# A change to a kernel

A Trainium2 kernel in raw Bass. Each change is traced through the code before it is run; then its result is given, and at the end why.

## The inputs

From the reference program:

~~~python
D_MODEL = 1024
BATCH = 1
SEQ = 256
DEPTH = 2
GRID_W = 64
CTX_LEN = 256
MIX_WIDTH = D_MODEL
N_BRANCH = 3
EPS = 1e-6
ROPE_THETA = 10000.0
SSD_HEAD_DIM = 64
SSD_HEADS = MIX_WIDTH // SSD_HEAD_DIM
SSD_GROUPS = 4
SSD_HPG = SSD_HEADS // SSD_GROUPS
SSD_STATE = 128
SSD_CONV = 5
SSD_CHUNK = 128
SSD_CONV_DIM = MIX_WIDTH + 2 * SSD_GROUPS * SSD_STATE
SSD_PROJ = MIX_WIDTH + SSD_CONV_DIM + 2 * SSD_HEADS
RWKV_HEAD_DIM = 64
RWKV_HEADS = MIX_WIDTH // RWKV_HEAD_DIM
RWKV_DECAY_LORA = 64
RWKV_AAA_LORA = 64
RWKV_GATE_LORA = 128
RWKV_GN_EPS = 64e-5
RWKV_PROJ = 3 * MIX_WIDTH + RWKV_DECAY_LORA + RWKV_AAA_LORA + RWKV_GATE_LORA
RWKV_SPLITS = [MIX_WIDTH, 2 * MIX_WIDTH, 3 * MIX_WIDTH, 3 * MIX_WIDTH + RWKV_DECAY_LORA, 3 * MIX_WIDTH + RWKV_DECAY_LORA + RWKV_AAA_LORA]
NA_HEAD_DIM = 64
NA_HEADS = MIX_WIDTH // NA_HEAD_DIM
NA_ROWS = 8
NA_COLS = 16
NA_QBLK = 16
NA_PROJ = 3 * MIX_WIDTH
GATE_PROJ = N_BRANCH * D_MODEL
MOE_GROUPS = 4
MOE_EXPERTS_PER_GROUP = 4
~~~

The reference program's inputs, by name, type and shape:

~~~text
x: float32 [1, 256, 1024]
c: float32 [1, 1024]
ctx: float32 [1, 256, 1024]
c_ctx: float32 [1024]
w_mod: float32 [2, 1024, 6144]
b_mod: float32 [2, 6144]
norm1_w: float32 [2, 1024]
norm2_w: float32 [2, 1024]
w_in: float32 [2, 1024, 12576]
ssd_conv_w: float32 [2, 5, 2048]
ssd_conv_b: float32 [2, 2048]
ssd_dt_bias: float32 [2, 2, 16]
ssd_a_log: float32 [2, 2, 16]
ssd_d: float32 [2, 16]
ssd_norm_w: float32 [2, 1024]
rwkv_mu: float32 [2, 3328]
rwkv_w0: float32 [2, 2, 1024]
rwkv_w2: float32 [2, 2, 64, 1024]
rwkv_a0: float32 [2, 2, 1024]
rwkv_a2: float32 [2, 2, 64, 1024]
rwkv_g2: float32 [2, 128, 1024]
rwkv_k_k: float32 [2, 1024]
rwkv_k_a: float32 [2, 1024]
rwkv_r_k: float32 [2, 16, 64]
rwkv_ln_w: float32 [2, 1024]
rwkv_ln_b: float32 [2, 1024]
na_rpb: float32 [2, 16, 15, 31]
w_branch: float32 [2, 3, 1024, 1024]
w_out: float32 [2, 1024, 1024]
moe_w_group: float32 [2, 1024, 4]
moe_b_group: float32 [2, 4]
moe_w_expert: float32 [2, 1024, 16]
moe_b_expert: float32 [2, 16]
moe_w_gate: float32 [2, 16, 1024, 768]
moe_w_up: float32 [2, 16, 1024, 768]
moe_w_down: float32 [2, 16, 768, 1024]
final_norm_w: float32 [1024]
~~~

## The kernel

This version passes the check below. Parts that the changes do not touch are left out, as marked.

~~~python
from collections import namedtuple
from contextlib import ExitStack, contextmanager
import numpy as np
import concourse.bass as bass
from concourse import mybir
F32 = mybir.dt.float32
ALU = mybir.AluOpType
ACT = mybir.ActivationFunctionType
AX = mybir.AxisListType
P = 128
D = 1024
KT = D // P
LC = 256
TT = 512
NT = TT // P
# ... lines 16 to 36 left out
N_CONST = _layout([("ident", P), ("ones", P), ("headones", P), ("rope_perm", P), ("cos", 256),
                   ("sin", 256), ("up", P), ("strict", 2 * 64), ("inclusive", 2 * 64), ("eye64", 64),
# ... lines 39 to 51 left out
def constants():
# ... lines 53 to 77 left out
    before = (j[:, None] < j[None]).astype(np.float32)
# ... lines 79 to 82 left out
    put("inclusive", np.stack([m + both64 for m in strict], 1))
# ... lines 84 to 101 left out
        self.before = before
# ... lines 103 to 189 left out
def modulation(k):
    nc, l = k.nc, k.layer
    with ExitStack() as st:
        s = st.enter_context(phase(nc, "slab0 slab1 slab2 slab3 rows_part rows_done rows_in turned rows_free padded silu_c small rest vec "
                               "tokens square summed mean normed affine"))
        sc = st.enter_context(nc.sbuf_tensor(f"silu_c{l}", [P, KT, 32], F32))
# ... lines 196 to 226 left out
        def _(act):
# ... lines 228 to 238 left out
            for j in range(4):
# ... lines 240 to 242 left out
                nc.scalar.activation(rows[:, j % 2], k.bank[1 + j], ACT.Copy).then_inc(s.rows_in, 1)
# ... lines 244 to 432 left out
class ModAhead:
    def __init__(self, k, layer, blocks, ring, sums, turned, part, silu, selector, before=0):
        self.k, self.layer, self.first, self.n, self.ring, self.silu, self.selector = k, layer, blocks[0], len(blocks), ring, silu, selector
        self.acc, self.turned, self.tiles, self.before = sums, turned, KT * len(blocks), before
        self.RING = ring.shape[1]
        self.part = part.rearrange("p (c b n) -> p c b n", c=2, b=self.n)
# ... lines 439 to 444 left out
    def add(self, v, do, i, loaded, free):
# ... lines 446 to 456 left out
        if kt == KT - 1:
            for c in range(2):
                do.do(nc.vector.transpose(self.turned, self.acc[c]))
                do.do(nc.vector.tensor_reduce(self.part[:, c, b], self.turned.rearrange("p (n q) -> p n q", q=32), AX.X, ALU.add))
    def sums(self, bank):
        nc = self.k.nc
        for j in range(4):
            parts = self.part.rearrange("p c b (m j) -> p j (c b m)", j=4)[:, j]
# ... lines 465 to 478 left out
def residual_out(k, ws, s, t0, sq, shifts, parts, spare, const_sums):
# ... lines 480 to 483 left out
    banks = [b[:, t0:] for b in k.bank[0:4]]
# ... lines 485 to 515 left out
    def squares(act):
        nc.scalar.activation(const_sums[:, 0, 1, 0:1], const(k, "eps"), ACT.Sqrt)
        for m in range(KT):
            if 1 <= m <= nc_:
                for f in range(KT):
                    c = classes[m - 1]
                    nc.scalar.activation(shifts[m - 1][:, P * f:P * f + P], const(k, "ident"), ACT.Copy, scale=k.mod[:, 24 + f, c:c + 1])
# ... lines 523 to 527 left out
        tt = nc.vector.tensor_tensor
# ... lines 529 to 556 left out
def ssd_mix(k, xbc, wdt, par, y, t0):
# ... lines 558 to 563 left out
    with ExitStack() as st:
        s = st.enter_context(phase(nc, "logits act vec summed grown xturned xtok swapped sines cosines roped bturned btok masked rates segments powers products reads "
                                       "keyed weighted state0 state1 spread shares passed scaled added diagonal skipped " + STREAM + " padded taps taps_free"))
# ... lines 567 to 585 left out
        A, OFF, S, Y, CB = k.bank[0:2], k.bank[2], (k.bank[6], k.bank[3]), k.bank[4:6], k.bank[7]
# ... lines 587 to 605 left out
        def _(pe):
            mm, turn = nc.tensor.matmul, nc.tensor.transpose
            def states(g):
                pe.wait_ge(s.btok, g + 1)
                for c in range(3):
                    n = 3 * g + c
                    pe.wait_ge(s.keyed, n + 1)
                    if n >= 2:
                        pe.wait_ge(s.spread, n - 1)
# ... lines 615 to 617 left out
            def segments(u):
                g, t = units[u]
                pe.wait_ge(s.masked, u + 1)
# ... lines 621 to 630 left out
            def passed(u):
                g, t = units[u]
                pe.wait_ge(s.spread, 3 * g + 3)
# ... lines 634 to 742 left out
        def _(act):
# ... lines 744 to 750 left out
            def first_state(g):
                n = 3 * g
                act.wait_ge((s.state0, s.state1)[n % 2], n // 2 + 1)
                if g:
                    act.wait_ge(s.spread, n)
                if g >= 2:
                    act.wait_ge(s.passed, per * (g - 1))
                ac(H[:, g % 2, :, 0], S[n % 2].rearrange("p (d c) -> p d c", d=2), ACT.Copy).then_inc(s.spread, 1)
            def convolved(n):
# ... lines 760 to 762 left out
                ac(raw[:, n % 2, :, 2:2 + LC], three(k.bank[n % 4], 2), ACT.Copy).then_inc(s.padded, 1)
# ... lines 764 to 766 left out
            def take_x(j):
                half, t = j // 4, j % 4
                act.wait_ge(s.xturned, j + 1)
                ac(xtok[:, t, 512 * half:512 * half + 512], k.bank[(4 if half else 6) + j % 2], ACT.Copy).then_inc(s.xtok, 1)
            def take_b(g):
                act.wait_ge(s.bturned, g + 1)
                ac(btok[g].rearrange("p t n -> p (t n)"), k.bank[6 + g % 2], ACT.Copy).then_inc(s.btok, 1)
# ... lines 774 to 810 left out
        def _(pool):
# ... lines 812 to 817 left out
            def masked(u):
# ... lines 819 to 821 left out
                tt(mk[:, u % 2], tri.unsqueeze(2).to_broadcast([P, 2, 4, P]), da[:, :, t, heads(g)].unsqueeze(3).to_broadcast([P, 2, 4, P]), ALU.mult).then_inc(s.masked, 1)
# ... lines 823 to 828 left out
            for j in range(8):
                cosines(j)
                if j == 3:
                    pool.wait_ge(s.vec, 4)
                    masked(0)
                if j == 5:
                    masked(1)
            for u in range(NU):
                pool.wait_ge(s.xtok, 4 if units[u][0] < 2 else 8)
                shares(u)
                if u + 2 < NU:
                    masked(u + 2)
        @block.vector
        def _(v):
# ... lines 843 to 857 left out
            def spread(g):
                for c in range(1, 3):
                    n = 3 * g + c
                    v.wait_ge((s.state0, s.state1)[n % 2], n // 2 + 1)
                    v.wait_ge(s.spread, n)
                    if g >= 2 and c == 1:
                        v.wait_ge(s.passed, per * (g - 1))
                    into = H[:, g % 2, :, c].rearrange("p d (h c) -> p d h c", h=4)
                    do.do(tt(into, H[:, g % 2, :, c - 1].rearrange("p d (h c) -> p d h c", h=4),
                             exf[:, TOTAL, pair(c), heads(g)].unsqueeze(3).to_broadcast([P, 2, 4, 64]), ALU.mult))
                    tt(H[:, g % 2, :, c], H[:, g % 2, :, c], S[n % 2].rearrange("p (d c) -> p d c", d=2), ALU.add).then_inc(s.spread, 1)
# ... lines 869 to 958 left out
            spread(0)
            reads(0)
            for u in range(NU + 1):
# ... lines 962 to 971 left out
                if u < NU:
                    added(u)
                    if u % per == 1 and g + 1 < GROUPS:
                        spread(g + 1)
# ... lines 976 to 982 left out
def branch_streams(k, t0):
# ... lines 984 to 989 left out
    with ExitStack() as st:
        s = st.enter_context(phase(nc, "loaded0 loaded1 z_done silu_done multiplied square summed sum root scaled qk_done qk_out v_done v_out "
                                       "gate_done proj_done sig_done merged gate2_done proj2_done sig2_done product2 merged2 "
                                       "cleared bias0 bias1 added masked scores scored exped recip turned turned_out weighed saved spread rates "
# ... lines 994 to 998 left out
        sc, pt, part, mx = sb("sc", 4, TT), sb("pt", 4, NT, P), sb("part", 2, P), sb("mx", 4, 2)
# ... lines 1000 to 1017 left out
        S, T, Y = k.bank[0:4], k.bank[4:6], k.bank[6:8]
# ... lines 1019 to 1066 left out
        def _(pool):
# ... lines 1068 to 1072 left out
            mask = const(k, "namask").rearrange("p (o c) -> p o c", o=1).to_broadcast([P, 4, 256])
            for f in range(KT):
                pool.wait_ge((s.bias0, s.bias1)[f % 2], 128 * (f // 2 + 1))
                dst = bias[:, f % 2, :, LC:]
                nc.gpsimd.tensor_tensor(dst, dst, mask, ALU.add).then_inc(s.added, 1)
                pool.wait_ge(s.added, f + 1)
                nc.gpsimd.tensor_scalar(dst, dst, 8.0, None, ALU.mult).then_inc(s.masked, 1)
# ... lines 1080 to 1089 left out
        def _(pe):
# ... lines 1091 to 1148 left out
            def weigh(u):
# ... lines 1150 to 1152 left out
                nc.tensor.transpose(Y[u % 2][:, P:2 * P], rate[:, u % 2], const(k, "ident")).then_inc(s.spread, 1)
# ... lines 1154 to 1205 left out
        def _(act):
# ... lines 1207 to 1221 left out
            def queries_and_keys():
                for j in range(16):
                    act.wait_ge(s.qk_done, j + 1)
                    ac(qk[:, j, first[j // 8]:], k.bank[j % 4][:, first[j // 8]:], ACT.Copy).then_inc(s.qk_out, 1)
# ... lines 1226 to 1228 left out
            def values():
                for j in range(8):
                    act.wait_ge(s.v_done, j + 1)
                    ac(vtok[:, j % 4, 512 * (j // 4):512 * (j // 4) + 512], k.bank[j], ACT.Copy).then_inc(s.v_out, 1)
# ... lines 1233 to 1242 left out
            def turned(j):
# ... lines 1244 to 1247 left out
                ac(pt[:, j % 4].rearrange("p t c -> p (t c)")[:, 0:keys(q)], T[j % 2][:, 0:keys(q)], ACT.Copy).then_inc(s.turned_out, 1)
            def low_inputs():
                act.wait_ge(s.low_vec, 1)
                for j in range(2):
                    act.wait_ge(s.low_done, j + 1)
                    ac(raw[:, j, :, 1:1 + LC], three(T[j], 2), ACT.Copy).then_inc(s.low_raw, 1)
# ... lines 1254 to 1275 left out
        def _(v):
# ... lines 1277 to 1306 left out
            def score(j):
# ... lines 1308 to 1310 left out
                v.wait_ge(s.masked, f + 1)
# ... lines 1312 to 1317 left out
            def inverse_sum(j):
                v.wait_ge(s.exped, j + 1)
                u, h = j // 2, j % 2
                if u >= 2:
                    v.wait_ge(s.spread, u - 1)
                nc.vector.reciprocal(rate[:, u % 2, 64 * h:64 * h + 64], mx[:, j % 4, 1:2].to_broadcast([P, 64])).then_inc(s.recip, 1)
            def save(u):
                f, q = units[u]
                v.wait_ge(s.spread, u + 1)
# ... lines 1327 to 1329 left out
                nc.vector.tensor_copy(part[:, u % 2], Y[u % 2][:, P:2 * P]).then_inc(s.rates, 1)
                v.wait_ge(s.rates, u + 1)
                tt(y[:, f, P * q:P * q + P], Y[u % 2][:, 0:P], part[:, u % 2], ALU.mult).then_inc(s.saved, 1)
# ... lines 1333 to 1424 left out
def rwkv_heads(k, y, t0):
# ... lines 1426 to 1428 left out
    NC = 8
    LOOPED = TURNS - 2
    first_out = t0 // 64
    out_chunks = range(first_out, NC)
    segs = slice(t0 // LC, 2)
    with ExitStack() as st:
        s = st.enter_context(phase(nc, "w_in0 w_in1 w_in2 second_in dec low_in low_free passed proj rawin derived pcd mid shifted kfd wa wa_in gate gate_in kksq kkn "
                                       "normin invn sig less cen inner grown exps dsum feat rdec bonus_in bonus_d bvd bvr rpd "
                                       "tmade tok gdone nevac gevac masked comp small xin prod0 prod1 ev_a ev_v g1 g1in p2 p2a g3 g3in "
# ... lines 1438 to 1446 left out
        half, em, gg, fixed = sb("half", 2, NC), sb("em", 2, NC), sb("gg", 2, NC), sb("fixed", 2)
        ops = sb("ops", 2, 6, NC, 64)
        OFF64, IN_KEY, OUT_KEY, OUT, KEY, RATED = range(6)
        second_w3 = ops[:].rearrange("p h j c t -> p (h j c t)")[:, 0:3 * D].rearrange("p (j kt c) -> p j kt c", j=3, kt=KT)
        inverses = sb("inv", 2, 7, NC, 64)
        inv = [inverses[:, h] for h in range(2)]
        x16, u16 = sb("x16", PAD16), sb("u16", 64)
        ag, vt = sb("ag", 2, NC, 2, 64), sb("vt", 2, NC, 64)
        rp = sb("rp", 2, NC, 64)
# ... lines 1456 to 1462 left out
        spread = lambda ap, m=NC: one(ap).to_broadcast([P, m, 64])
# ... lines 1464 to 1470 left out
        GRAM_BANKS, OTHER_BANK = ((1, 2), (5, 6)), 3
        RATE_BANKS, GATE_BANK, NORM_BANK, GTV_BANKS, P2_BANKS = (4, 0), 4, 0, (4, 0), ((1, 2), (3, 6))
        MOVE_BANKS, N_BANKS, CHAIN_BANKS, Y_BANK, SUM_BANK = ((0, 1), (3, 4)), (2, 6), (0, 3), 4, 0
        in_pairs = lambda first: k.banks[:, 512 * first:512 * first + 1024].rearrange("p (c j t) -> p c j t", c=NC, j=2)
        gram_of, moves_of = ([in_pairs(first) for first, _ in pair] for pair in (GRAM_BANKS, MOVE_BANKS))
        def mask(name, swapped):
            return const(k, name)[:, 64 * swapped:64 * swapped + 64]
        def slot(h, name):
            return ops[:, h, OFF64] if name == "o64" else inv[h][:, SLOT[name]]
        flat = lambda h, name: slot(h, name).rearrange("p c t -> p (c t)")
        by_head = lambda ap: ap.rearrange("p (h c w) -> p h c w", h=2, c=NC)
        turned16 = lambda ap: ap.rearrange("p (m x j) -> p j x m", m=2 * NC, x=2)
# ... lines 1483 to 1494 left out
        wu = [inv[h][:, 0:2].rearrange("p a c t -> p (a c t)").rearrange("p (c t) -> p c t", c=NC) for h in range(2)]
# ... lines 1496 to 1547 left out
        def _(pe):
# ... lines 1549 to 1553 left out
            def hold(sem, count):
                pe.wait_ge(sem, count)
                pe.sem_inc(s.passed, 1)
# ... lines 1557 to 1572 left out
                mm(k.bank[GATE_BANK][:, 0:n], g2[:], low[:, 1, t0:], start=True, stop=True).then_inc(s.gate, 1)
                pe.wait_ge(s.gate, c(1, 1))
                pe.sem_inc(s.low_free, 1)
                pe.wait_ge(s.kksq, c(1, 1))
                mm(k.bank[NORM_BANK], const(k, "headones"), tmp, start=True, stop=True).then_inc(s.kkn, 1)
            def turns(banks, src, place, by=eye64):
                for c in range(NC):
                    for h, z in PAIRS:
                        cell(banks[h], place(h, z), 64 * c, 64, src(z)[H[h], chunk(c)], by[H[h]], True, s.tmade if c == NC - 1 else None)
            def key_turns(b, j):
                hold(s.dec, b(6, 2 * j + 2))
                if j:
                    hold(s.tok, b(8, 2))
                turns(KEY_BANKS[j], lambda z: bb[:, j, z], lambda h, z: z ^ h)
            def value_turns(b):
                hold(s.shifted, b(3, 2))
                turns(V_BANKS, lambda z: vv, lambda h, z: z, centre64)
            def left_turns(b):
                hold(s.dec, b(6, 6))
                hold(s.tok, b(8, 4))
                turns(LEFT_BANKS, lambda z: ce[:, z], lambda h, z: z)
            def gram_pair(b, j, part, free, done=None):
                for c in range(4 * part, 4 * part + 4):
                    for h, z in PAIRS:
                        if c == 4 * part and z == 0 and free:
                            hold(*free[h])
                        both = slice(1 if h and not j else 0, 2 if c >= first_out else 1)
                        if both.start == both.stop:
                            continue
                        m = mm(gram_of[h][H[z ^ h], c, both], bb[H[h], j, z, chunk(c)], cc[H[h], both, z, chunk(c)], start=True, stop=True, skip_group_check=True)
                        if done is not None and c % 4 == 3:
                            m.then_inc(done, 1)
            def gram_other(b):
                for c in range(NC):
                    for z in range(2):
# ... lines 1608 to 1614 stand in the diff
                if g:
                    _, a, v = AFTER[g - 1]
                    hold(s.ev_a, b(N_EV_A, a))
# ... lines 1618 to 1624 stand in the diff
                        hold(s.xin, b(4, 4))
                        hold(s.small, b(BLOCK_STEPS, BLOCK_STEPS))
                    if (g, i) == (1, 2):
                        hold(s.bvd, b(1, 1))
                    for c in range(NC):
                        for h, left, right, _, cross, _, bank in products:
                            for q in range(2):
                                cell(bank, q ^ cross, 64 * c, 64, slot(h, left)[H[q], c], slot(h, right)[H[q], c], True,
                                     (s.prod0, s.prod1)[h] if c == NC - 1 else None)
                    if i == 0 and filler:
# ... lines 1635 to 1641 stand in the diff
                            cell(GTV_BANKS[h], q ^ h, 64 * c, 64, ops[H[q], h, IN_KEY, c], vt[H[q], h, c], True, s.g1 if c == NC - 1 else None)
            def apply_inverse(b):
                hold(s.g1in, b(2, 2))
                _, a, v = AFTER[-1]
                hold(s.ev_a, b(N_EV_A, a))
                hold(s.ev_v, b(N_EV_V, v))
                for c in range(NC):
                    for h in range(2):
                        for q in range(2):
                            cell(P2_BANKS[h][c // 4], q ^ h, 128 * (c % 4), 128, slot(h, "X")[H[q], c],
# ... lines 1652 to 1657 stand in the diff
                    both = slice(0 if c >= first_out else 1, 2)
                    for h, z in PAIRS:
                        q = H[z ^ h]
                        m = mm(moves_of[z][H[h], c, both], wu[h][q, c, 0:64], ops[q, h, OUT:KEY + 1][:, both, c], start=True, stop=True, skip_group_check=True)
                        if c == NC - 1:
                            m.then_inc(s.g3, 1)
                for c in range(NC):
                    if c == 4:
                        filler(1)
                    for h, z in PAIRS:
                        q = H[z ^ h]
                        cell(N_BANKS[z], h, 64 * c, 64, ops[q, h, KEY, c], wu[h][q, c, 64:128], c == 0)
                    for h, z in PAIRS:
                        q = H[z ^ h]
                        cell(N_BANKS[z], h, 64 * c, 64, ops[q, h, RATED, c], vt[q, h, c], False, s.g3 if c == NC - 1 else None)
                filler(1)
# ... lines 1674 to 1680 stand in the diff
                    for h in range(2):
                        cell(Y_BANK, h, 64 * c, 64, vt[:, h, c], ops[:, h, OUT_KEY, c], False)
            def across(z, pos, done=None):
                c = ORDER64[z][pos]
                if c >= first_out:
                    for h in range(2):
                        cell(Y_BANK, h, 64 * c, 64, state(z, pos)[H[h]], rp[H[h], z, c], False, done)
            def step(b, pos):
                for z in range(2):
                    if pos > 1:
                        hold((s.st0, s.st1)[z], b(6, pos - 1))
                    for h in range(2):
                        cell(CHAIN_BANKS[z], h, 0, 64, mt[z][H[h], ORDER64[z][pos]], state(z, pos)[H[h]], True, (s.ch0, s.ch1)[z])
            def crossing(b, c, kept, filler):
                if b:
                    hold(s.g3in, b(4, 4))
                    hold(s.rin, b(2, 2))
                    step(b, 1)
                    filler(2)
                    step(b, 2)
                if c:
                    hold(s.rawin, kept)
                    value_turns(c)
                if b:
                    step(b, 3)
                    for pos in range(1, 4):
                        for z in range(2):
                            across(z, pos)
                if c:
                    key_turns(c, 0)
                if b:
                    step(b, 4)
                    for z in range(2):
                        across(z, 4)
                if b:
                    filler(2)
                if c:
                    key_turns(c, 1)
                if b:
                    step(b, 5)
                    for z in range(2):
                        across(z, 5)
                if c:
                    left_turns(c)
                if b:
                    step(b, 6)
                    for z in range(2):
                        across(z, 6)
                if b and not c:
                    filler(2)
                if c:
                    hold(s.rdec, c(2, 2))
                    gram_pair(c, 0, 0, [(s.tok, c(8, 5)), (s.tok, c(8, 6))])
                if b:
                    for z in range(2):
                        hold((s.st0, s.st1)[z], b(6, 6))
                        across(z, 7, s.y_done if z else None)
                if c:
                    gram_pair(c, 0, 1, [(s.tok, c(8, 7)), (s.tok, c(8, 8))], s.gdone)
                    gram_other(c)
                    if b:
# ... lines 1742 to 1748 stand in the diff
                mm(k.bank[SUM_BANK][:, 0:n], const(k, "headones"), yq[:, t0:], start=True, stop=True).then_inc(s.var_d, 1)
            LAST = (8, 8) + 9 * (2,) + (3, 3)
            def mix(b, c, raws, ended, gating=False):
                at = [0, 0]
                def late_gates(count):
                    for _ in range(LAST[at[1]]):
                        i, kt = at[0] // KT, at[0] % KT
                        if kt == 0:
                            hold(tile_in[LATE_PLACE[i]], 16 * LATE_LOADS[i])
                            if i < 2:
                                hold(s.rawin, raws)
# ... lines 1760 to 1766 stand in the diff
                def filler(count):
                    if not c:
                        late_gates(count)
                        return
                    for _ in range(count):
                        j, kt = STEP_ORDER[at[0] // KT], at[0] % KT
                        if kt == 0:
                            hold(w_in[j], b(16, 16))
# ... lines 1775 to 1781 stand in the diff
                            gate_step(at[0] // KT, kt, j, RAW_BANK[j], s.proj)
                        else:
                            projection_step(j, kt)
                        at[0] += 1
                filler(4)
                if c:
                    hold(s.low_in, c(32, 32))
                    if ended:
                        hold(s.vlog, ended(1, 1))
                    decay_and_rate(0, RATE_BANKS)
                filler(6)
                inverse(b, 0)
                filler(1)
                inverse(b, 1, filler)
                if c:
                    hold(s.wa_in, c(4, 2))
                    decay_and_rate(1, RATE_BANKS)
                filler(1)
                inverse(b, 2)
                if c:
                    gate_and_norm(c)
                filler(1)
                if c:
                    hold(s.gate_in, c(1, 1))
                    hold(s.normin, c(1, 1))
                gram_times_v(b)
                inverse(b, 3)
                filler(1)
                apply_inverse(b)
                filler(1)
                chunk_products(b, filler)
                inside(b)
                crossing(b, c, b(3, 8), filler)
                assert at[0] == (3 * KT if c else 5 * KT), at
# ... lines 1816 to 1862 left out
        def _(act):
            ac = nc.scalar.activation
            def keep(j, c, nth, banks=RAW_BANK, gating=False):
                act.wait_ge(s.proj, nth)
                act.wait_ge(s.shifted, c(3, (3, 1, 2)[j]))
                if gating:
                    ac(parts.early_gates[:, j, 0:n], k.bank[banks[j]][:, t0:], ACT.Copy).then_inc(s.rawin, 1)
                    return
                ac(raw[:, j, segs if j == 0 else slice(0, 2), 1:1 + LC],
                   k.bank[banks[j]][:, WHOLE[j]:].rearrange("p (a c) -> p a c", c=LC), ACT.Copy).then_inc(s.rawin, 1)
# ... lines 1873 to 1881 left out
            def gate(c, at):
                act.wait_ge(s.gate, c(1, 1))
                ac(y[:, at, t0:], one(k.bank[GATE_BANK][:, 0:n]), ACT.Copy).then_inc(s.gate_in, 1)
            def key_rates(c):
                act.wait_ge(s.wa_in, c(4, 4))
                for z in range(2):
                    ac(bb[:, 1, z], aa[:, z], ACT.Identity, bias=p1(KEEP_A), scale=p1(KA)).then_inc(s.sig, 1)
            def inverse_norm(c):
                act.wait_ge(s.normin, c(1, 1))
                ac(tmp, tmp, ACT.Ln).then_inc(s.less, 1)
            def inverse_norm_end(c):
                act.wait_ge(s.less, c(1, 1))
                ac(tmp, tmp, ACT.Exp, scale=-0.5, bias=fixed[:, 0:1]).then_inc(s.invn, 1)
            def decay_powers(c):
                act.wait_ge(s.cen, c(1, 1))
                act.wait_ge(s.inner, c(2, 2))
                ac(ld, ci, ACT.Exp, scale=DECAY_SCALE).then_inc(s.grown, 1)
                ac(em[:], half[:], ACT.Exp, scale=-DECAY_SCALE)
                act.wait_ge(s.grown, c(1, 1))
                ac(cc[:], cc[:], ACT.Exp, scale=-DECAY_SCALE).then_inc(s.exps, 1)
            def tokens(b):
                act.wait_ge(s.tmade, b(16, 4))
                for h in range(2):
                    ac(vt[:, h], eight(k.bank[V_BANKS[h]]), ACT.Copy).then_inc(s.tok, 1)
                for j in range(2):
                    act.wait_ge(s.tmade, b(16, 4 * j + 8))
                    for h in range(2):
                        ac(ops[:, h, KEY + j], eight(k.bank[KEY_BANKS[j][h]]), ACT.Copy).then_inc(s.tok, 1)
                act.wait_ge(s.tmade, b(16, 16))
                for h in range(2):
                    ac(ag[:, h, :, 0], eight(k.bank[LEFT_BANKS[h]]), ACT.Copy).then_inc(s.tok, 1)
            def bonus_bias(b):
                act.wait_ge(s.bvd, b(1, 1))
                ln = lns[:, parity(b)]
                ac(bv[:, t0:], bv[:, t0:], ACT.Identity, bias=ln[:, 1:2]).then_inc(s.bvr, 1)
# ... lines 1917 to 1926 stand in the diff
                for z in range(2):
                    for j in range(2):
                        to, at = 32 * j + 16 * (1 - z), 16 * (1 - z)
                        ac(inverses[H[z], :, SLOT["o"], :, to:to + 16], blocks[H[z], :, :, at:at + 16], ACT.Identity,
                           scale=pick(4 + 2 * j + z)[H[z]]).then_inc(s.comp, 1)
            def spread_rows(b):
                act.wait_ge(s.small, b(BLOCK_STEPS, INVERTED))
                for q in range(2):
                    for j in range(2):
                        ac(split16(spread16[1])[H[q], :, j], turned_block(q, 1), ACT.Identity, scale=pick(j)[H[q]]).then_inc(s.comp, 1)
            def spread_blocks(b):
                cols = [slice(32 * j, 32 * j + 32) for j in range(2)]
                act.wait_ge(s.small, b(BLOCK_STEPS, X_TURNED))
                for j in range(2):
                    ac(inverses[:, :, SLOT["X"], :, cols[j]], by_head(back16[0]), ACT.Identity, scale=pick(2 + j)).then_inc(s.xin, 1)
                act.wait_ge(s.small, b(BLOCK_STEPS, Q_TURNED))
                for j in range(2):
                    ac(slot(0, "q1")[:, :, cols[j]], by_head(back16[1])[:, 0], ACT.Identity, scale=pick(2 + j)).then_inc(s.xin, 1)
            def key_grams(b, part):
                chunks = slice(4 * part, 4 * part + 4)
                both = 2 if 4 * part >= first_out else 1
                act.wait_ge(s.gdone, b(14, 10 + 4 * part))
                for h in range(2):
                    ac(ops[:, h, IN_KEY:IN_KEY + both, chunks], gram_of[h][:, chunks, 0:both].rearrange("p c j t -> p j c t"), ACT.Copy).then_inc(s.gevac, 1)
            def inverse(b, g):
                for h, nth, into, how, bank in EVACUATIONS[g]:
                    if how == "copy":
                        act.wait_ge((s.prod0, s.prod1)[h], b(2 * N_PROD, 2 * nth))
                        ac(slot(h, into), eight(k.bank[bank]), ACT.Copy).then_inc(s.ev_a, 1)
            def gram_times_v(b):
                act.wait_ge(s.g1, b(4, 4))
                for h in range(2):
                    ac(ag[:, h, :, 1], eight(k.bank[GTV_BANKS[h]]), ACT.Copy).then_inc(s.g1in, 1)
            def apply_inverse(b):
                act.wait_ge(s.p2, b(8, 4))
                for h in range(2):
                    ac(wu[h][:, 0:4], three(k.bank[P2_BANKS[h][0]], 4), ACT.Copy).then_inc(s.p2a, 1)
                act.wait_ge(s.p2, b(8, 8))
                for h in range(2):
                    ac(wu[h][:, 4:8], three(k.bank[P2_BANKS[h][1]], 4), ACT.Copy).then_inc(s.p2a, 1)
            def y_out(b):
                act.wait_ge(s.y_done, b(2, 4))
                ac(yb[:, t0:], k.bank[Y_BANK][:, t0:], ACT.Copy).then_inc(s.ysum, 1)
# ... lines 1970 to 2036 left out
            def first_keep(j):
                act.wait_ge(s.proj, j + 1)
                ac(raw[:, j, segs if j == 0 else slice(0, 2), 1:1 + LC],
                   k.bank[FIRST_BANK[j]][:, WHOLE[j]:].rearrange("p (a c) -> p a c", c=LC), ACT.Copy).then_inc(s.rawin, 1)
# ... lines 2041 to 2068 left out
        def _(pool):
# ... lines 2070 to 2087 left out
            nc.gpsimd.memset(ops[:, 1, OFF64], 0.0).then_inc(s.derived, 1)
# ... lines 2089 to 2092 left out
            nc.gpsimd.memset(ops[:, 0, OFF64], 0.0).then_inc(s.derived, 1)
# ... lines 2094 to 2099 left out
        def _(v):
# ... lines 2101 to 2124 left out
            def centre(f, c):
                for z, pre in ((0, ce), (1, ci)):
                    f.put(ts(half[:, z], eight(pre[:, z])[:, :, 63], 0.5, None, ALU.mult))
                f.settle()
                hb = [half[:, z].unsqueeze(2).to_broadcast([P, NC, 64]) for z in range(2)]
                f.put(tt(eight(ci[:, 0]), eight(ce[:, 0]), hb[0], ALU.subtract))
                f.put(tt(eight(ce[:, 1]), hb[1], eight(ci[:, 1]), ALU.subtract))
                f.settle()
                v.sem_inc(s.cen, 1)
            def unit_key(f, c):
                v.wait_ge(s.invn, c(1, 1))
                f.put(stt(kk, kf, p1(KK), tmp, ALU.mult, ALU.mult))
            def key(f, c, z):
                v.wait_ge(s.sig, c(2, z + 1))
                f.put(tt(bb[:, 1, z], bb[:, 1, z], kf, ALU.mult))
            def away(f, c, z):
                f.put(stt(aa[:, z], kk, -1.0, aa[:, z], ALU.mult, ALU.mult))
            def key_sum(f, c):
                f.put(tt(ks, bb[:, 1, 0], bb[:, 1, 1], ALU.add))
            def key_weigh(f, c):
                f.put(stt(ks, ks, p1(RK), r, ALU.mult, ALU.mult))
            def decayed(c, j, z):
                tt(bb[:, j, z], bb[:, j, z], ld[:, z], ALU.mult).then_inc(s.dec, 1)
            def decayed_left(c, z):
                tt(ce[:, z], ce[:, z], kk, ALU.mult).then_inc(s.dec, 1)
            def features_done(f, c):
                f.settle()
                v.wait_ge(s.dec, c(6, 6))
                v.sem_inc(s.bonus_in, 1)
            def bonus(m, b):
                v.wait_ge(s.bonus_d, b(1, 1))
                stt(bv[:, t0:], k.bank[BONUS_BANK][:, t0:], 0.5, vv[:, t0:], ALU.mult, ALU.mult).then_inc(s.bvd, 1)
                for z, a, e, w in ((0, 0, 1, 7), (1, 1, 0, 3), (1, 5, 4, 3), (1, 0, 7, 1)):
                    m.put(tt(gg[:, z, a:a + w], em[:, z, a:a + w], em[:, z, e:e + w], ALU.mult))
            def gram(b):
                for h, made in enumerate((gram_of[0][:, :, 0], eight(k.bank[OTHER_BANK]))):
# ... lines 2161 to 2173 stand in the diff
                i.settle()
                for q in range(2):
                    i.put(stt(into(q), right(q), pick(1)[H[q]], into(q), ALU.mult, ALU.add))
                i.settle()
            def product16(i, size, left, right, into):
                shape, cube = [P, size, size, size], size ** 3
                at = [products16[:, n:n + cube].rearrange("p (i m j) -> p i m j", i=size, m=size) for n in range(0, 8 * size * size, cube)]
                for n, a in enumerate(at):
                    i.put(tt(a, left[:, n].unsqueeze(2).to_broadcast(shape), right[:, n].rearrange("p j m -> p m j").unsqueeze(1).to_broadcast(shape), ALU.mult))
                i.settle()
                for n, a in enumerate(at):
                    i.put(nc.vector.tensor_reduce(into[:, n], a, AX.X, ALU.add))
                i.settle()
            def pairs_of_two(i, x, low):
                shape, m = [P, 4, 2], products16[:, 0:8].rearrange("p (k i) -> p k i", k=4)
                i.do(nc.vector.tensor_copy(x[:, :, 2:4, 0:2], low[:, :, 2:4, 0:2]))
                i.do(tt(m, low[:, :, 2:4, 1], x[:, :, 1:2, 0].to_broadcast(shape), ALU.mult))
                i.do(tt(x[:, :, 2:4, 0], x[:, :, 2:4, 0], m, ALU.add))
# ... lines 2192 to 2198 stand in the diff
                i.do(nc.vector.transpose(rows16, turned16(packed)))
                rows, low = split16(rows16), low16[:, 0:256].rearrange("p (a b) -> p a b", a=16)
                swap = lambda ap, q: ap.rearrange("p a b -> p b a") if q else ap
                picked(i, lambda q: low[H[q]], lambda q: swap(rows[H[q], :, 0], q), lambda q: swap(rows[H[q], :, 1], q))
                i.put(nc.vector.tensor_copy(diagonal(x16, 1)[:, :, 1:2, 0:1], diagonal(low16, 1)[:, :, 1:2, 0:1]))
                pairs_of_two(i, diagonal(x16, 2), diagonal(low16, 2))
                for size in (4, 8):
                    first, second = slice(0, size), slice(size, 2 * size)
                    x_at, low_at = diagonal(x16, size), diagonal(low16, size)
                    u = u16[:, 0:8 * size].rearrange("p (k m j) -> p k j m", j=size, m=size)
                    product16(i, size, low_at[:, :, second, first], x_at[:, :, first, first], u)
                    product16(i, size, x_at[:, :, second, second], u, x_at[:, :, second, first])
                for q in range(2):
                    for j in range(2):
                        i.put(ts(split16(spread16[0])[H[q], :, j], turned_block(q, 0), pick(j)[H[q]], None, ALU.mult))
                i.settle()
                i.do(nc.vector.transpose(turned16(back16[0]), spread16[0]))
                v.wait_ge(s.comp, b(12, 12))
                i.do(nc.vector.transpose(turned16(back16[1]), spread16[1]))
                for q in range(2):
                    for j in range(2):
                        i.put(ts(slot(1, "q1")[H[q ^ 1], :, 32 * j:32 * j + 32], by_head(back16[1])[H[q], 1], pick(2 + j)[H[q]], None, ALU.mult))
                i.end()
            def inverse(b, g):
                for h, nth, into, how, bank in EVACUATIONS[g]:
                    if how == "copy":
                        continue
                    v.wait_ge((s.prod0, s.prod1)[h], b(2 * N_PROD, 2 * nth))
                    dst, src = slot(h, into), eight(k.bank[bank])
                    if how == "vcopy":
                        nc.vector.tensor_copy(dst, src).then_inc(s.ev_v, 1)
                    elif how == "add":
                        tt(dst, dst, src, ALU.add).then_inc(s.ev_v, 1)
                    else:
                        tt(dst, src, spread(eye64), ALU.add).then_inc(s.ev_v, 1)
            def chunk_moves(b):
                v.wait_ge(s.g3, b(8, 4))
                v.wait_ge(s.rpd, b(2, 2))
                for z in (1, 0):
                    tt(mt[z], moves_of[z][:, :, 1], spread(eye64), ALU.add).then_inc(s.g3in, 1)
                    tt(rp[:, z, first_out:], moves_of[z][:, first_out:, 0], rp[:, z, first_out:], ALU.add).then_inc(s.rin, 1)
            def chunk_sums(b):
                v.wait_ge(s.g3, b(8, 8))
                for z in range(2):
                    tt(nw[z], eight(k.bank[N_BANKS[z]]), gg[:, z].unsqueeze(2).to_broadcast([P, NC, 64]), ALU.mult).then_inc(s.g3in, 1)
# ... lines 2244 to 2246 left out
                for z in range(2):
                    c = ORDER64[z][pos]
                    v.wait_ge((s.ch0, s.ch1)[z], b(12, 2 * pos))
                    stt(state(z, pos + 1), k.bank[CHAIN_BANKS[z]][:, 0:64], gg[:, z, c:c + 1], nw[z][:, c], ALU.mult, ALU.add)\
                        .then_inc((s.st0, s.st1)[z], 1)
            def out(m, b, at):
                v.wait_ge(s.root, b(1, 1))
                v.wait_ge(s.ysum, b(1, 1))
                m.do(tt(yb[:, t0:], yb[:, t0:], yq[:, t0:], ALU.mult))
                v.wait_ge(s.bvr, b(1, 1))
                ln = lns[:, parity(b)]
                m.do(stt(yb[:, t0:], yb[:, t0:], ln[:, 0:1], bv[:, t0:], ALU.mult, ALU.add))
                m.do(tt(y[:, at, t0:], one(yb[:, t0:]), y[:, at, t0:], ALU.mult))
            def mix(b, c, m, f, i, before, ahead):
                block_inverses(i, b)
                inverse(b, 0)
                if before:
                    out(m, *before)
                bonus(m, b)
                m.settle()
                inverse(b, 1)
                if c:
                    v.wait_ge(s.rpd, b(2, 2))
                    v.wait_ge(s.rawin, c(3, 3))
                    v.wait_ge(s.pcd, c(1, 1))
                    shift_key(f, c)
                    sums(f, c, 0)
                masks(b, IN_KEY, 0, "strict")
                inverse(b, 2)
                if c:
                    sums(f, c, 1)
                    bound_norm(f, c)
                    centre(f, c)
                inverse(b, 3)
                if c:
# ... lines 2282 to 2287 stand in the diff
                    shift_mix(f, c, 3, 0, r)
                    unit_key(f, c)
                    key(f, c, 0)
                    key(f, c, 1)
                    f.settle()
                    away(f, c, 0)
                chunk_moves(b)
                chunk_sums(b)
                if c:
                    away(f, c, 1)
                    key_sum(f, c)
                    f.settle()
                    v.wait_ge(s.exps, c(1, 1))
                    decayed(c, 0, 0)
                chain(b, 1)
                if c:
                    decayed(c, 0, 1)
                chain(b, 2)
                if c:
                    decayed(c, 1, 0)
                chain(b, 3)
                if c:
                    decayed(c, 1, 1)
                    decayed_left(c, 0)
                chain(b, 4)
                if c:
                    decayed_left(c, 1)
                chain(b, 5)
                if c:
                    key_weigh(f, c)
                chain(b, 6)
                if c:
                    features_done(f, c)
                    f.end()
# ... lines 2322 to 2388 left out
def expert_front(k, rt, ws, slots, t0, tok, st, s, on_positions, on_weights):
# ... lines 2390 to 2470 left out
    def roots_and_turns(act):
        ac = nc.scalar.activation
        squares(act)
        act.wait_ge(s.raw, 1)
        ac(raw_in[:], k.bank[5][:, 0:n_tok], ACT.Copy).then_inc(s.raw_in, 1)
        act.wait_ge(s.token_sum, 1)
        ac(root, token_sums, ACT.Sqrt, scale=1.0 / D, bias=const(k, "eps")).then_inc(s.root, 1)
# ... lines 2478 to 2480 left out
        for j, (n, half) in enumerate(halves):
# ... lines 2482 to 2486 left out
            ac(tok[:, n, 512 * half:512 * half + 512], k.bank[j % 4], ACT.Copy, scale=rate[:, n]).then_inc(s.tok_in, 1)
# ... lines 2488 to 2490 left out
        tt, ts, B4 = nc.vector.tensor_tensor, nc.vector.tensor_scalar, [P, nt, 4]
# ... lines 2492 to 2682 left out
def experts(k, rt, tok, ws, t0):
# ... lines 2684 to 2687 left out
    with ExitStack() as st:
# ... lines 2689 to 2749 left out
        def _(act):
            ac = nc.scalar.activation
            def take_tokens(r, half):
                act.wait_ge(s.gathered, 2 * r + half + 1)
                ac(xs[:, 4 * half:4 * half + 4].rearrange("p a c -> p (a c)"), k.bank[half], ACT.Copy).then_inc(s.gath_in, 1)
            def take_scatter(r):
                act.wait_ge(s.sturned, r + 1)
                ac(oht[:, r % 2], k.bank[7][:, 0:n], ACT.Copy).then_inc(s.s_in, 1)
# ... lines 2758 to 2761 left out
            for r in range(R):
# ... lines 2763 to 2768 left out
                ac(hid[:, 0:4].rearrange("p a c -> p (a c)"), wide[0], ACT.Copy)
                ac(hid[:, 4:6].rearrange("p a c -> p (a c)"), wide[1][:, 0:256], ACT.Copy).then_inc(s.hid_in, 1)
# ... lines 2771 to 2773 left out
                for half in range(2):
# ... lines 2775 to 2778 left out
                    ac(ys[:, 512 * half:512 * half + 512], outs[half], ACT.Copy).then_inc(s.ys_in, 1)
# ... lines 2780 to 2852 left out
def experts_rows(k, rt, tok, ws):
# ... lines 2854 to 2857 left out
    with ExitStack() as st:
# ... lines 2859 to 2950 left out
        def _(act):
            ac = nc.scalar.activation
            uses = [0]
            def take_turned(dst):
                for half in range(2):
# ... lines 2956 to 2958 left out
                    ac(to, turned[half][:, 0:to.shape[1] * to.shape[2]].rearrange("p (a c) -> p a c", c=to.shape[2]), ACT.Copy).then_inc(s.turned_in, 1)
# ... lines 2960 to 2971 left out
            def take_out(g, half):
                m, tiles = 2 * g + half, ws.first_of["down", g, half] + HT
                for i in range(ROUNDS):
# ... lines 2975 to 2980 left out
                    ac(ys[:, i], outs[i], ACT.Copy).then_inc(s.ys_in, 1)
            def take_back(t):
                for half in range(2):
                    act.wait_ge(s.back, 2 * t + half + 1)
                    ac(k.acc[:, 4 * half:4 * half + 4, P * t:P * t + P], k.bank[2 * (t % 2) + half].rearrange("p (f c) -> p f c", f=4), ACT.Copy).then_inc(s.acc_in, 1)
# ... lines 2986 to 3010 left out
            for t in range(NT):
                act.wait_ge(got[t], 32)
                ac(first[:, t], first[:, t], ACT.Copy, scale=rt.share[:, t, 0:1]).then_inc(s.weighed, 1)
# ... lines 3014 to 3182 left out
        k.banks = st.enter_context(nc.psum_tensor("banks", [P, 8 * 512], F32))[:]
        k.bank = [k.banks[:, 512 * i:512 * i + 512] for i in range(8)]
# ... lines 3185 to 3273 left out
~~~

## The check

Each version is built for the chip and then run in the instruction-level simulator with its race detector on. The run must end, and the outputs must be finite and agree with the reference within bounds. A version can fail by a data race, a semaphore race, a deadlock, NaN or inf, wrong values, a read of memory that it has not written, or a refusal by the build. The simulator fills memory that was never written with NaN and refuses most reads of bytes that still belong to an earlier tile.

## Change 1, to the kernel above

~~~diff
--- before.py
+++ after.py
@@ -1608,7 +1608,7 @@
                         cell(OTHER_BANK, z, 64 * c, 64, bb[H[1], 0, z, chunk(c)], ce[H[1], z, chunk(c)], True, s.gdone if c == NC - 1 else None)
             def bonus(b):
                 hold(s.bonus_in, b(1, 1))
-                hold(s.nevac, b(6, 4))
+                hold(s.nevac, b(4, 4))
                 hold(s.comp, b(12, 4))
                 mm(k.bank[BONUS_BANK], const(k, "headones"), ks, start=True, stop=True).then_inc(s.bonus_d, 1)
             def inverse(b, g, filler=None, filled=1):
@@ -1618,7 +1618,7 @@
                     hold(s.ev_v, b(N_EV_V, v))
                 for i, products in enumerate(STAGES[g]):
                     if g == 0:
-                        hold(s.gevac, b(4, 4))
+                        hold(s.gevac, b(6, 6))
                         hold(s.comp, b(12, 8))
                         hold(s.xin, b(4, 2))
                     if (g, i) == (1, 0):
@@ -1635,7 +1635,7 @@
                         filler(filled)
             def gram_times_v(b):
                 hold(s.tok, b(8, 8))
-                hold(s.masked, b(4, 2))
+                hold(s.masked, b(6, 2))
                 for c in range(NC):
                     for h in range(2):
                         for q in range(2):
@@ -1652,6 +1652,7 @@
                                  ag[H[q], h, c].rearrange("p a t -> p (a t)"), True, s.p2 if c % 4 == 3 else None)
             def chunk_products(b, filler):
                 hold(s.p2a, b(4, 2))
+                hold(s.masked, b(6, 4))
                 for c in range(NC):
                     if c == 4:
                         hold(s.p2a, b(4, 4))
@@ -1674,7 +1675,7 @@
             def inside(b):
                 hold(s.g3in, b(4, 1))
                 hold(s.rin, b(2, 1))
-                hold(s.masked, b(4, 4))
+                hold(s.masked, b(6, 6))
                 for c in out_chunks:
                     for h in range(2):
                         cell(Y_BANK, h, 64 * c, 64, wu[h][:, c, 64:128], ops[:, h, OUT, c], c == first_out)
@@ -1742,7 +1743,7 @@
                         filler(2)
                         variance(b)
                     for part in range(2):
-                        gram_pair(c, 1, part, [] if part else [(s.nevac, c(6, 6)), (s.nevac, c(6, 5))], s.gdone)
+                        gram_pair(c, 1, part, [] if part else [(s.gevac, c(6, 1)), (s.gevac, c(6, 2))], s.gdone)
                     bonus(c)
             def variance(b):
                 pe.wait_ge(s.sq, b(1, 1))
@@ -1760,7 +1761,7 @@
                             else:
                                 hold(s.sig_done, i - 1)
                             if i == 1:
-                                hold(s.gevac, b(4, 4))
+                                hold(s.gevac, b(6, 6))
                         gate_step(3 + i, kt, LATE_PLACE[i], LATE_BANKS[i], s.gate_done)
                         at[0] += 1
                     at[1] += 1
@@ -1775,7 +1776,7 @@
                         if at[0] == 0:
                             hold(s.rawin, raws)
                         if at[0] == KT:
-                            hold(s.gevac, b(4, 4))
+                            hold(s.gevac, b(6, 6))
                         if at[0] == 2 * KT:
                             hold(s.rawin, b(3, 7))
                         if gating:
@@ -1917,10 +1918,14 @@
             def corners(h, made):
                 for rows, cols in ((slice(0, 32), slice(32, 64)), (slice(96, 128), slice(0, 32))):
                     ac(slot(h, "o64")[rows, :, cols], made[rows, :, cols], ACT.Copy).then_inc(s.comp, 1)
+            def receptance_gram(h):
+                ac(ops[:, h, OUT, first_out:], gram_of[h][:, first_out:, 1], ACT.Copy).then_inc(s.gevac, 1)
             def gram(b):
-                act.wait_ge(s.nevac, b(6, 2))
+                act.wait_ge(s.nevac, b(4, 2))
+                receptance_gram(0)
                 corners(0, gram_of[0][:, :, 0])
-                act.wait_ge(s.nevac, b(6, 4))
+                act.wait_ge(s.nevac, b(4, 4))
+                receptance_gram(1)
                 corners(1, eight(k.bank[OTHER_BANK]))
             def off_blocks():
                 blocks = by_head(packed)
@@ -2161,13 +2166,9 @@
                     v.wait_ge(s.gdone, b(14, 4 + 2 * h))
                     blocks = by_head(packed)[:, h]
                     ts(blocks, made[:, :, 0:32], pick(2), None, ALU.mult).then_inc(s.nevac, 1)
-                    v.wait_ge(s.nevac, b(6, 2 * h + 1))
+                    v.wait_ge(s.nevac, b(4, 2 * h + 1))
                     stt(blocks, made[:, :, 32:64], pick(3), blocks, ALU.mult, ALU.add).then_inc(s.nevac, 1)
-                for h in (1, 0):
-                    if h == 0:
-                        v.wait_ge(s.comp, b(12, 2))
-                    tt(ops[:, h, OUT, first_out:], gram_of[h][:, first_out:, 1], spread(mask("inclusive", h), NC - first_out), ALU.mult).then_inc(s.nevac, 1)
-                v.wait_ge(s.nevac, b(6, 4))
+                v.wait_ge(s.nevac, b(4, 4))
             def picked(i, into, left, right):
                 for q in range(2):
                     i.put(ts(into(q), left(q), pick(0)[H[q]], None, ALU.mult))
@@ -2192,7 +2193,7 @@
                 i.do(tt(m, x[:, :, 2, 0:2], x[:, :, 3, 2:3].to_broadcast(shape), ALU.mult))
                 i.do(tt(x[:, :, 3, 0:2], x[:, :, 3, 0:2], m, ALU.add))
             def masks(b, j, first, name):
-                v.wait_ge(s.gevac, b(4, 4))
+                v.wait_ge(s.gevac, b(6, 6))
                 for h in range(2):
                     tt(ops[:, h, j, first:], ops[:, h, j, first:], spread(mask(name, h), NC - first), ALU.mult).then_inc(s.masked, 1)
             def block_inverses(i, b):
@@ -2282,6 +2283,7 @@
                     shift_sum(f, c, 2)
                     shift_mix(f, c, 2, 2, vv)
                     shift_sum(f, c, 0)
+                masks(b, OUT, first_out, "inclusive")
                 masks(b, OUT_KEY, first_out, "inclusive")
                 v.wait_ge(s.p2a, b(4, 4))
                 if c:
~~~

### Trace

1. The diff, hunk by hunk.
 - `bonus`: the `nevac` target goes from b(6, 4) to b(4, 4).
 - `inverse`, g = 0: `gevac` goes from b(4, 4) to b(6, 6).
 - `gram_times_v`: `masked` goes from b(4, 2) to b(6, 2).
 - `chunk_products`: a new hold on `masked` b(6, 4).
 - `inside`: `masked` goes from b(4, 4) to b(6, 6).
 - `crossing`: the holds before the second `gram_pair` change from `nevac` 6 (h=0) and 5 (h=1) to `gevac` 1 (h=0) and 2 (h=1).
 - `late_gates` and `filler`: `gevac` becomes b(6, 6).
 - ScalarE `gram`: new `receptance_gram(h)` copies `gram_of[h][:, first_out:, 1]` into `ops[:, h, OUT]`, with a `gevac` increment, before each `corners`.
 - VectorE `gram`: the two masked evacuations into OUT go, together with `v.wait_ge(s.comp, b(12, 2))`.
 - `masks`: `gevac` becomes b(6, 6).
 - VectorE `mix`: a new `masks(b, OUT, first_out, "inclusive")` before the OUT_KEY one.

2. Do the totals fit? `nevac` per block is now two h times two ops, so 4. `gevac` is 2 from `receptance_gram` plus 2 from each of the two `key_grams` parts, so 6. `masked` is three calls of 2: IN_KEY reaches 2, OUT 4, OUT_KEY 6. These match b(4, ·), b(6, ·) and b(6, ·) in every printed wait. Unprinted waits cannot be checked.

3. Is the data ready for `receptance_gram`? VectorE's first op waits `gdone` b(14, 4), which `gram_pair(c, 0, 1, ..., s.gdone)` supplies with one increment for each of four PAIRS at c = 7. MATMULs complete in program order, so all that the two `gram_pair(c, 0, ...)` calls write in both `gram_of` is written by then. ScalarE's `nevac` 2 follows that wait. The index-1 half is written for c >= first_out, exactly the copied range. The operands are PSUM in, SBUF out, fp32 on ScalarE, which is legal.

4. Could ScalarE and VectorE meet in one PSUM bank? For h=0 VectorE reads `gram_of[0]` (banks 1, 2), then raises `nevac` to 2. ScalarE begins on those banks after 2, while VectorE is on OTHER_BANK 3. ScalarE's `corners(1, ...)` reads bank 3 after `nevac` 4, when VectorE is finished there. `receptance_gram(1)` reads banks 5 and 6, which VectorE no longer reads in `gram`. These pairs stay apart.

5. What did the removed wait do? Before, VectorE's h=0 evacuation waited `comp` 2, that is both instructions of `corners(0, gram_of[0][:, :, 0])`, and only then incremented `nevac` to 6. TensorE held `nevac` 6 before overwriting `gram_of[0]`. So `nevac` 6 covered three readers of banks 1 and 2: VectorE's blocks, VectorE's OUT evacuation and ScalarE's corners.

6. What covers the corners now? ScalarE's order is: wait `nevac` 2, `receptance_gram(0)` with `gevac` 1, two `corners(0)` copies with `comp` 1 and 2, wait `nevac` 4, `receptance_gram(1)` with `gevac` 2, `corners(1)`. TensorE's hold for h=0 is `gevac` c(6, 1). For the first block it passes at value 1, when `receptance_gram(0)` completes; both corner copies are still ahead of ScalarE at that moment.

7. Does TensorE then write the bytes they read? With j = 1, `both = slice(1 if h and not j else 0, ...)` starts at 0, so `mm(gram_of[h][H[z ^ h], c, both], ...)` writes index 0 as well. For h=0, z=0, c=0 it writes rows 0:64 of chunk 0, index 0. `corners(0)` reads rows 0:32, columns 32:64 and rows 96:128, columns 0:32 of that index for all eight chunks. The bytes overlap. They also share bank and quadrant, and the Trainium skill's PSUM page says a TensorE write and a ScalarE read there at once raise a collision and give wrong data.

8. Does another TensorE hold order it? `gram_other(c)` prints no hold on `comp`. The printed `filler` holds are on `w_in`, `rawin` and `gevac`. `bonus(c)` holds `comp` 4, but it is issued after both `gram_pair` parts. The h=1 hold, `gevac` 2, does come from an instruction behind the corners on ScalarE's FIFO, but it is taken only once, at the h=1, z=0 matmul of chunk 0, and stands in front of that one and the later ones. PAIRS is in a left-out line. If it visits h=0 first, the h=0, z=0 matmul is issued after `gevac` 1 alone. If h=1 came first, `gevac` 2 would stand ahead of it. The natural (0, ...) order and the ascending holds 1, 2 point to h=0 first.

9. Is the h=1 side safe? `gram_of[1]` is read only by `receptance_gram(1)`, whose increment is `gevac` 2, and TensorE holds exactly that. `corners(1)` reads bank 3, which that matmul does not write.

10. Is OUT in SBUF safe? `receptance_gram` overwrites the previous block's OUT. Its readers, `chunk_products` and `inside`, precede the new grams on TensorE, whose in-order completion feeds `gdone` and so `nevac` 2. The new mask of OUT waits `gevac` 6, and `chunk_products` waits `masked` 4 before reading `ops[q, h, OUT:KEY + 1]`. This closes.

11. Could the new hold hang? VectorE reaches `masks(b, OUT, ...)` after `inverse(b, 3)`, before its `p2a` wait and before `chunk_moves`, and needs only `gevac` 6. That comes from `key_grams` once `gdone` is 10 and 14. TensorE's `gram_pair(c, 1, 0)` needs `gevac` 1 and 2, and these need only `nevac` 2 and 4, which rest on `gdone` 4 and 6. No cycle appears.

12. Weighing. Counts, OUT hazards and progress hold. The fault is at the moved release of banks 1 and 2: `gevac` 1 is raised before `corners(0)` reads them, and the VectorE wait on `comp` 2 that carried that ordering is gone. A race detector is expected to report TensorE's write against ScalarE's read, in PSUM. The remaining doubt is the unseen PAIRS order.

Verdict before the run: it fails with a data race (chance of passing: 10 in 100).

### Result

The version failed with a data race.

~~~text
PsumBankConflict: PSUM bank conflict (core 0): PE WRITE(banks) and the earlier Activation READ(banks) both use PSUM bank 1, partitions 0-31, and nothing orders them: the earlier instruction is Activation instruction #315 and engine PE is only synchronized with Activation instructions through #314.
Prior Instruction I-11567 : ACT Activation out=[dt.float32@ops0_set+32:[[6144, 32], [64, 8], [1, 32]]] in=[dt.float32@banks_set+544:[[4096, 32], [128, 8], [1, 32]], 0, 1, 0] func=ActivationFunctionType.Copy  update:S[comp_4]++1
Current Instruction I-5391 :  PE Matmult out=[dt.float32@banks_set+512:[[4096, 64], [1, 128]]] in=[dt.float32@cc0_set:[[2048, 64], [1024, 2], [1, 64]], dt.float32@bb0_set+1024:[[2048, 64], [1, 64]]] start_tensor_calc=True stop_tensor_calc=True tile_size=(64, 64) tile_position=(0, 0) 
~~~

## Trying a fix

Step 6 found it, with step 7. Activation #315 reads `banks` at 544 (512 + 32): the first `corners(0)` copy. PE is synchronized only through #314, `receptance_gram(0)`, by `gevac` 1, and writes from 512. The release must follow both corner reads; swapping the calls supplies that without another hold.

~~~diff
--- before.py
+++ after.py
@@ -1923,6 +1923,6 @@
             def gram(b):
                 act.wait_ge(s.nevac, b(4, 2))
+                corners(0, gram_of[0][:, :, 0])
                 receptance_gram(0)
-                corners(0, gram_of[0][:, :, 0])
                 act.wait_ge(s.nevac, b(4, 4))
                 receptance_gram(1)
~~~

`gevac` 1 now comes from an instruction behind both `corners(0)` copies, so the TensorE hold covers every ScalarE read of banks 1 and 2. Both calls still follow `nevac` 2, and `comp` and `gevac` keep their totals. `gevac` 2 already covers banks 5 and 6, and `bonus` holds `comp` 4. No cyclic wait is added. The remaining risk is an unprinted `gevac`, `nevac` or `masked` count, or an ordering that the removed VectorE wait supplied. Chance of passing: 88 in 100.

The patched version passed the check.

The run confirms that releasing banks 1 and 2 after both `corners(0)` copies ends the conflict; the patched version was not run on a chip. The patch cures the fault and keeps the change. It gives up only the early `receptance_gram(0)`. A `comp` hold beside `gevac` in `crossing` would also serve. The forecast's "every ScalarE read of banks 1 and 2" is too wide: `key_grams` reads them later, after `gdone` 10.

## Why change 1 failed

The Trainium skill's PSUM page gives the rule: two engines in one bank and 32-partition quadrant must be ordered. By that page a TensorE write meeting a ScalarE read raises `PSUM_COLLISION` and mostly returns wrong data, so a chip would be harmed whenever the two overlap in time. Before the change, VectorE's `v.wait_ge(s.comp, b(12, 2))` stood ahead of `nevac` 6, which TensorE held.

The trace in hindsight. The verdict before the run was right. Steps 5 to 7 decided it.

Step 9 is false where it says "`gram_of[1]` is read only by `receptance_gram(1)`": `key_grams` also reads `gram_of[h]` for h=1, though only after `gdone` 10, so the safe h=1 finding stands.

Step 8 guessed the order of PAIRS, defined in a left-out line. The message settles that `gevac` 2 did not stand ahead of the h=0, z=0 matmul. The patched version keeps every count, and its pass agrees with steps 2 and 11 on totals and progress.

To carry over. When a change moves the release of a buffer to a new semaphore, list every reader the old chain covered and check that the next writer's holds, taken together, put the write after all of them; here a removed cross-engine wait had carried ScalarE's corner reads.
